# A change to a kernel

A Trainium2 kernel in raw Bass. Each change is traced through the code before it is run; then its result is given, and at the end why.

## The inputs

From the reference program:

~~~python
D_MODEL = 1024
BATCH = 1
SEQ = 512
DEPTH = 1
SSD_EXPAND = 2
D_INNER = SSD_EXPAND * D_MODEL
SSD_HEAD_DIM = 64
SSD_HEADS = D_INNER // SSD_HEAD_DIM
SSD_GROUPS = 8
SSD_STATE = 128
SSD_CONV = 5
SSD_CHUNK = 128
CONV_DIM = D_INNER + 2 * SSD_GROUPS * SSD_STATE
ATTN_HEAD_DIM = 64
ATTN_Q_HEADS = D_MODEL // ATTN_HEAD_DIM
ATTN_KV_HEADS = 4
ATTN_WIDTH = ATTN_Q_HEADS * ATTN_HEAD_DIM
KV_WIDTH = ATTN_KV_HEADS * ATTN_HEAD_DIM
WINDOW = 128
BLOCK = 128
N_BUCKETS = 32
MAX_DISTANCE = 128
D_FF = 4 * D_MODEL
EPS = 1e-6
IN_SPLITS = (D_INNER, CONV_DIM, 2 * SSD_HEADS, ATTN_WIDTH, KV_WIDTH, KV_WIDTH, 2 * D_MODEL)
N_IN = sum(IN_SPLITS)
N_MEM = 256
MIX_WIDTH = D_MODEL
M_HEADS = 4
M_WIDTH = MIX_WIDTH // 2
M_DV = M_WIDTH // M_HEADS
M_DK = M_DV // 2
CONV_K = 4
CHUNK = 64
F_BIAS_LO = 3.0
F_BIAS_HI = 6.0
A_HEADS = 4
A_DV = 128
A_WIDTH = A_HEADS * A_DV
Q_LORA = 256
KV_LORA = 128
NOPE_DIM = 128
ROPE_DIM = 64
A_QK = NOPE_DIM + ROPE_DIM
ROPE_THETA = 10000.0
X_HEADS = 4
def setup_inputs(seed=0):
    out = dict(first_inputs(seed))
    for name, value in second_inputs(seed + 1).items():
        if name != "x":
            out[name + "_2"] = value
    return out
def setup_inputs(seed=0):
    import zlib
    import numpy as np
    out = dict(_drawn_inputs(seed))
    spreads = {}
    factors = {'d_skip': 2.787,
     'attn_sink': 8.0,
     'norm_mix_g_2': 4.614,
     'conv_b_2': 7.895,
     'b_igate_2': 64.0,
     'm_out_g_2': 8.0,
     'cq_norm_g_2': 8.0,
     'ckv_norm_g_2': 6.325,
     'qk_norm_q_2': 8.0,
     'qk_norm_k_2': 8.0,
     'a_out_g_2': 7.409,
     'norm_x_g_2': 8.0,
     'norm_mem_g_2': 8.0,
     'xq_norm_g_2': 8.0,
     'xk_norm_g_2': 8.0,
     'norm_ffn_g_2': 4.51}
    for name, (base, spread) in spreads.items():
        noise = np.random.default_rng([zlib.crc32(name.encode()), seed]).standard_normal(out[name].shape)
        drawn = base * np.exp(spread * noise) if base else spread * noise
        out[name] = __import__('jax').numpy.asarray(drawn.astype(out[name].dtype))
    for name, factor in factors.items():
        out[name] = (out[name] * factor).astype(out[name].dtype)
    return out
~~~

## The kernel

This version passes the check below. Parts that the changes do not touch are left out, as marked.

~~~python
from contextlib import ExitStack
import numpy as np
import concourse.bass as bass
from concourse import mybir
F32 = mybir.dt.float32
F32R = mybir.dt.float32r
I32 = mybir.dt.int32
ALU = mybir.AluOpType
ACT = mybir.ActivationFunctionType
AX = mybir.AxisListType
P = 128
S = 512
T = S // P
D = 1024
DB = D // P
EPS = 1e-6
NEG = -1e30
D_INNER, GROUPS, STATE, HEADS, HD = 2048, 8, 128, 32, 64
R = HEADS // GROUPS
# ... lines 20 to 36 left out
ARENA = 10240
PIECES = 4
def build_program(nc, io, out):
    ctx = ExitStack()
    with ctx:
        def sb(name, shape, dt=F32):
            return ctx.enter_context(nc.sbuf_tensor(name, shape, dt))
        semaphores = {}
        def sem(name):
            if name not in semaphores:
                semaphores[name] = ctx.enter_context(nc.semaphore(name))
            return semaphores[name]
        table = sb("rel_table", [P, 16])
        warm = sb("warm", [P, 1])
        one = sb("one", [P, 1])
        lstat = sb("latent_stats", [P, 64])
        ident = sb("ident", [P, P])
# ... lines 54 to 59 stand in the diff
        h_hi = sb("h_hi", [P, DB, S], F32R)
        h_lo = sb("h_lo", [P, DB, S], F32R)
        with nc.sbuf_tensor("a_free_hi", [P, 16, S], F32) as a_free_hi, nc.sbuf_tensor("a_free_lo", [P, 16, S], F32) as a_free_lo:
            pass
# ... lines 64 to 75 stand in the diff
        mem_dram = nc.dram_tensor("mem_features_saved", [P, DB * N_MEM], F32)
        def A(off, n):
            return arena[:, off:off + n]
# ... lines 79 to 169 left out
        class Linear:
            made = []
# ... lines 172 to 184 left out
        def column_panels(w, c0, n, width=256):
# ... lines 186 to 198 left out
        L_ssd = []
# ... lines 200 to 280 left out
        def dve_link(ins):
            steps["dve"] += 1
            ins.then_inc(dve_steps, 1)
            nc.vector.wait_ge(dve_steps, steps["dve"])
        def counted(semaphore, before):
            return lambda k: (semaphore, before + k + 1)
        def pe_panel(pe, L, i, j0, X, koff=0, ntok=S, only=None, ready=None, ks=None):
# ... lines 288 to 293 left out
            for j, off in enumerate(L.offs):
# ... lines 295 to 297 left out
                bank = banks[(L.b0 + j0 * L.nb + j) % 4]
# ... lines 299 to 310 left out
        def pe_panel_rows(pe, L, i, X, ready, koff=0):
# ... lines 312 to 326 left out
        def pe_panel_with_root(pe, L, i):
            pe_panel(pe, L, i, i, h_x, only=0)
            root_sum_pe(pe)
# ... lines 330 to 336 stand in the diff
            pe.wait_ge(split_ready, L.p0 + i + 1)
            for j in range(T // 2):
                if only is not None and j != only:
                    continue
# ... lines 341 to 346 stand in the diff
                        for n, (a, b) in enumerate(((xh, wh), (xl, wh), (xh, wl))):
                            mm = pe.matmul(banks[blk % 4][:, t * width:(t + 1) * width], a[:, k, tok], b,
                                           start=(k == 0 and n == 0), stop=(k == L.kb - 1 and n == 2))
                mm.then_inc(acc_ready, 1)
        def pe_linear(pe, L, X, koff=0, ntok=S, ready=None):
# ... lines 352 to 360 left out
        def acc(L, b, p0=0, p1=P, n=S):
# ... lines 362 to 364 left out
        def preload(act, func):
# ... lines 366 to 368 left out
            act.activation(warm[:], one[:], func).then_inc(warmed, 1)
        h_x = (h_hi, h_lo)
# ... lines 371 to 374 left out
        def pe_to_features(pe, src, tiles, nb, ring=banks[4:8], ready=None, first=0):
# ... lines 376 to 385 left out
        def act_to_features(act, dst, d0, nb, gain, tiles, ring=banks[4:8], first=0):
# ... lines 387 to 393 left out
        def dve_to_features(dve, dst, d0, nb, gain, tiles, ring=banks[4:8], first=0):
# ... lines 395 to 420 left out
        def dve_row_stats(dve, n, width, per=1):
# ... lines 422 to 428 left out
            dve.tensor_scalar(var[:, 0:n], src, 1.0 / width, EPS, ALU.mult, ALU.add).then_inc(rs_var, 1)
# ... lines 430 to 500 left out
        def unscaled_act(act, gain, ready, dst=h_x, slow=False):
            for b in range(DB):
                act.wait_ge(*ready(b))
                act.activation(dst[0][:, b, :], xT[:, b, :], ACT.Copy, scale=colv(gain, b)).then_inc(nx_hi, 1)
# ... lines 505 to 513 left out
        def unscaled_dve(dve, gain, b, dst=h_x):
            dve.wait_ge(nx_hi, nx_n["hd"] + 1)
            nx_n["hd"] += 1
            dve.scalar_tensor_tensor(dst[1][:, b, :], xT[:, b, :], colv(gain, b), dst[0][:, b, :].bitcast(F32), ALU.mult, ALU.subtract).then_inc(nx_lo, 1)
# ... lines 518 to 521 left out
        def residual_dve(dve, L, dst, gain, beside=None):
# ... lines 523 to 559 left out
        def start_pe(pe):
            pe.wait_ge(x_scaled, T)
            for b in range(DB + 1):
                if b < DB:
                    pe_to_features(pe, XIN, T, b + 1, first=b)
                if b:
                    pe_panel(pe, L_dt, 0, 0, h_x, ready=counted(tp_free, 0), ks=range(b - 1, b))
        def start_act(act):
            preload(act, ACT.Sqrt)
            act_row_stats(act, [(XIN[:, t, :], XSQUARE[:, t, :]) for t in range(T)], T, x_landed)
        def start_scale_act(act):
# ... lines 571 to 576 stand in the diff
            for t in range(2):
                dve.tensor_scalar(XIN[:, t, :], XIN[:, t, :], rstd[:, t:t + 1], None, ALU.mult).then_inc(x_scaled, 1)
            dve.wait_ge(cols_ready, 1)
            dve_to_features(dve, h_x, 0, DB, gain_of("pre_mix"), T)
# ... lines 581 to 600 left out
        def act_evac(act, L, dst):
            for b in range(L.n * L.nb):
                act.wait_ge(acc_ready, L.b0 + b + 1)
                act.activation(dst(b), acc(L, b), ACT.Copy).then_inc(acc_free, 1)
        o = 0
        DTA = A(o, 256); o += 256
        ADT = A(o, 256); o += 256
        OUTD = A(o, 256); o += 256
# ... lines 609 to 615 stand in the diff
        d_c_h = "p (d c h) -> p d c h"
        def dt_stage_pe(pe):
            ssd_block_pe(pe, 0, 0)
# ... lines 619 to 621 left out
            mm.then_inc(dt_pe, 1)
            pe.wait_ge(cols_ready, 2)
            ssd_block_pe(pe, 0, 1)
            ssd_block_pe(pe, 0, 2)
            pe.wait_ge(dt_dve, 3)
            adt = ADT.rearrange(c_h, c=T)
            for n, m in enumerate((m_le[:], m_ge[:], m_gt[:].bitcast(F32), m_lt[:].bitcast(F32))):
# ... lines 629 to 634 stand in the diff
            act.activation(tmps[7][:, 0:64], colv("a_log", 0, 64), ACT.Exp).then_inc(dt_act, 1)
            act.wait_ge(dt_dve, 1)
            act.activation(tmps[2], tmps[1], ACT.Exp).then_inc(dt_act, 1)
            act.wait_ge(dt_dve, 2)
            act.activation(tmps[4], tmps[3], ACT.Ln).then_inc(dt_act, 1)
            act.wait_ge(dt_pe, 2)
            act.activation(OUTD, banks[5][:, 0:256], ACT.Exp).then_inc(dt_act, 1)
            act.activation(STW, banks[5][:, 256:512], ACT.Exp).then_inc(dt_act, 1)
# ... lines 643 to 646 left out
            act.drain().then_inc(dt_act, 1)
# ... lines 648 to 655 left out
        def dt_stage_dve(dve):
            v, nab, e, u, lnu, d1, m, ea = tmps
            dve.wait_ge(cols_ready, 2)
            dve.wait_ge(dt_pe, 1)
            bias = colv("dt_bias", 0, 64).unsqueeze(1).broadcast_to([P, T, 64])
            dve_link(dve.tensor_tensor(v.rearrange(c_h, c=T), banks[4][:, 0:256].rearrange(c_h, c=T), bias, ALU.add))
            dve.scalar_tensor_tensor(nab, v, -1.0, v, ALU.mult, ALU.min).then_inc(dt_dve, 1)
            dve.wait_ge(dt_act, 2)
            dve.tensor_scalar(u, e, 1.0, None, ALU.add).then_inc(dt_dve, 1)
            dve.wait_ge(dt_act, 3)
            dve.wait_ge(dt_dve, 2)
            softplus_tail(dve, e, u, lnu, d1, m, nab)
            dve_link(dve.scalar_tensor_tensor(DTA, v, 0.0, nab, ALU.max, ALU.add))
# ... lines 669 to 678 stand in the diff
            for d in range(2):
                dve.tensor_tensor(stw[:, d], stw[:, d], dtv[:, :, d, :], ALU.mult)
        PB = [A(SSD_O, 3072).rearrange("p (b s) -> p b s", b=6), A(SSD_O + 3072, 3072).rearrange("p (b s) -> p b s", b=6)]
# ... lines 682 to 692 stand in the diff
        XTOK = [last2[0].rearrange(t_f, t=T), xa[:, 0:1024].rearrange(t_f, t=T)]
        ZTOK = [last2[1].rearrange(t_f, t=T), xa[:, 1024:2048].rearrange(t_f, t=T)]
# ... lines 695 to 698 left out
        def both_states(n):
            return HS[:, n:6 - n:5 - 2 * n, :]
# ... lines 701 to 707 stand in the diff
        hp = "p (h f) -> p h f"
        def head(ap, d, c, g):
            return ap.rearrange(d_c_h, d=2, c=T)[:, d, c, g * R:(g + 1) * R]
        def head_c(ap, d, c, g):
            return ap.rearrange(c_h, c=T)[:, c, d * 32 + g * R:d * 32 + (g + 1) * R]
        def over(ap, n):
            return ap.unsqueeze(2).broadcast_to([P, R, n])
        def masked(m):
            return m[:].unsqueeze(1).broadcast_to([P, R, P])
        def ssd_block(L3, b):
            return L3[b // 2], b % 2
        def conv_center_act(act, g, b):
            L, j = ssd_block(L_ssd[g], b)
            cb = conv_column(g, b)
            act.wait_ge(acc_ready, L.b0 + j + 1)
            act.activation(PB[g % 2][:, b, :], acc(L, j), ACT.Identity, scale=colv(f"conv_w{CONV // 2}", cb),
                           bias=colv("conv_b", cb)).then_inc(conv_raw, 1)
        def conv_column(g, b):
            return (16 + g, 24 + g, 2 * g, 2 * g + 1)[b]
        def conv_dve(dve, g, b):
            L, j = ssd_block(L_ssd[g], b)
            src, dst = acc(L, j), PB[g % 2][:, b, :]
            dve.wait_ge(conv_raw, 4 * g + b + 1)
            mid = CONV // 2
            others = [k for k in range(CONV) if k != mid]
            for k in others:
                s = k - mid
                lo, hi = max(0, -s), S - max(0, s)
                ins = dve.scalar_tensor_tensor(dst[:, lo:hi], src[:, lo + s:hi + s], colv(f"conv_w{k}", conv_column(g, b)), dst[:, lo:hi],
                                               ALU.mult, ALU.add)
                if k != others[-1]:
                    dve_link(ins)
            ins.then_inc(acc_free, 1)
        def conv_act(act, g, b):
            L, j = ssd_block(L_ssd[g], b)
            dst = PB[g % 2][:, b, :]
            if b < 4:
                act.wait_ge(acc_free, L.b0 + j + 1)
                act.activation(dst, dst, ACT.Silu).then_inc(conv_done, 1)
# ... lines 747 to 749 left out
        TOK = ((0, 4), (2, 7), (3, 5))
        def tok_pe(pe, g, which):
            for n in which:
                b, bank = TOK[n]
                pe.wait_ge(conv_done, 4 * g + b + 1)
                if g and n < 2:
                    pe.wait_ge(w2_done, 4 * g)
# ... lines 757 to 761 left out
        def tok_act(act, g, which):
            x_ = XTOK[g % 2]
            dsts = (btok, x_[:, :, 0:128], x_[:, :, 128:256])
            for n in which:
                b, bank = TOK[n]
                act.wait_ge(gt_ready, 3 * g + n + 1)
                act.activation(dsts[n], banks[bank][:].rearrange(t_f, t=T), ACT.Copy).then_inc(gt_done, 1)
# ... lines 769 to 783 left out
        def states_pe(pe, g):
            pe.wait_ge(gt_done, 3 * g + 3)
            pe.wait_ge(xw_done, g + 1)
            for n in range(3):
                for d in range(2):
                    mm = pe.matmul(STATE_BANK[n][:, d * 256:(d + 1) * 256], btok[:, chunk_of(d, n), :], state(d, n), start=True, stop=True)
# ... lines 790 to 795 stand in the diff
                    dve.tensor_copy(both_states(0), src).then_inc(st_done, 1)
                    continue
                dve.wait_ge(st_done, 3 * g + n)
                kept = CHD[:, n, :, g * R:(g + 1) * R].unsqueeze(3).broadcast_to([P, 2, R, HD])
# ... lines 800 to 822 stand in the diff
            u = 4 * g + c
            pe.wait_ge(st_done, 3 * g + 3)
# ... lines 825 to 833 left out
            pe.wait_ge(w2_done, u + 1)
            for h in range(R):
# ... lines 836 to 844 stand in the diff
        def chunk_steps_pool(pool, g, c):
# ... lines 846 to 875 stand in the diff
            dve.wait_ge(df_exp, u + 1)
            dve.wait_ge(df_ready, 2 * u + 2)
            cb = banks[7][:, 0:128].unsqueeze(1).broadcast_to([P, R, P])
            dve_link(dve.tensor_tensor(banks[4][:].rearrange(hl, h=R), ex, cb, ALU.mult))
            dve.wait_ge(dm_done, u + 1)
            dve.tensor_tensor(EX, banks[4][:], DM, ALU.mult).then_inc(w2_done, 1)
        def chunk_out_dve(dve, g, c):
# ... lines 883 to 886 left out
            decay = OUTD.rearrange(d_c_h, d=2, c=T)[:, d0:d1, c, g * R:(g + 1) * R].unsqueeze(3).broadcast_to([P, d1 - d0, R, HD])
            dve.wait_ge(y_ready, u + 1)
            dve.wait_ge(acc_free, L_ssd[g][2].b0 + 2)
# ... lines 890 to 926 left out
        def gate_act(act, L, b, dst, c0):
            act.wait_ge(acc_ready, L.b0 + b + 1)
            act.activation(dst, acc(L, b), ACT.Sigmoid, bias=colv("b_gate", c0 + b)).then_inc(acc_free, 1)
        def attn_gate_act(act, b):
# ... lines 931 to 937 stand in the diff
                pe_panel(pe, L_gate_ssd, b // 2, b // 2, h_x, only=b % 2, ks=ks)
                return
            L, j = ssd_block(L_ssd[g], b)
            if b < 4:
                pe_panel(pe, L, 0, 0, h_x, only=j, ks=ks)
            else:
                pe_panel_tokens(pe, L, 0, 0, h_x, only=j)
# ... lines 945 to 966 stand in the diff
            pe.wait_ge(y_done, 4 * GROUPS)
            gnorm_pe(pe, GROUPS - 1)
            pe_panel(pe, L_ssd_out, 0, 0, a_x, ks=range(0, 2 * GROUPS - 2))
        HIGH_BY_ACT = list(range(L_ssd[1][1].p0, L_gate_ssd.p0)) + [L_attn[1][0].p0, L_attn[1][1].p0] + [L_mlp[0][0][0].p0 + 1, L_u.p0 + 1] + [L.p0 for L in (L_va, L_low, L_vb, *L_gate_m)] + [L_out2.p0 + 2, L_out2.p0 + 3] + list(range(L_kx.p0, L_vx.p0 + 2))
        high_by_act, low_by_dve = sem("high_by_act"), sem("low_by_dve")
        LOW_SHARED = [L_attn[1][0].p0, L_out2.p0 + 2]
        def split_low_dve(dve, panel):
            slot, half = panel % 2, slice(DB * P, DB * 2 * P)
            dve.wait_ge(high_by_act, HIGH_BY_ACT.index(panel) + 1)
            dve.tensor_tensor(w_lo[:, slot, half], raw[:, slot, half], w_hi[:, slot, half].bitcast(F32), ALU.subtract).then_inc(low_by_dve, 1)
        def split_high_act(act, L, i=0):
# ... lines 978 to 980 left out
            act.activation(w_hi[:, slot, 0:size], raw[:, slot, 0:size], ACT.Copy).then_inc(high_by_act, 1)
# ... lines 982 to 987 stand in the diff
            conv_act(act, 0, 4)
            for g in range(GROUPS):
                conv_act(act, g, 5)
                tok_act(act, g, (0, 1))
# ... lines 992 to 1000 stand in the diff
                        split_high_act(act, L_ssd[g + 1][2])
                    if g + 2 < GROUPS and c == 2:
                        split_high_act(act, L_ssd[g + 2][0])
                    if g and c == 0:
                        act_to_features(act, a_x, 2 * g - 2, 2, gnorm_gain(g - 1), T, GN_RING)
# ... lines 1006 to 1014 stand in the diff
                        preload(act, ACT.Exp)
            gate_act(act, L_gate_ssd, 5, SSD_GATE[5], 0)
            preload(act, ACT.Sqrt)
            gnorm_act(act, GROUPS - 1)
            for b in range(6, DB):
                gate_act(act, L_gate_ssd, b, SSD_GATE[b], 0)
            act_to_features(act, a_x, 2 * GROUPS - 2, 2, gnorm_gain(GROUPS - 1), T, GN_RING)
# ... lines 1022 to 1031 stand in the diff
                    if g and c == 0:
                        dve_to_features(dve, a_x, 2 * g - 2, 2, gnorm_gain(g - 1), T, GN_RING)
# ... lines 1034 to 1039 stand in the diff
        YS = A(0, 4096).rearrange("p (b s) -> p b s", b=8)
        mixed = sem("mixed")
# ... lines 1042 to 1091 left out
        def attn_pe(pe, units, mem, hooks=None):
            n0 = at_base["pe"]
            at_base["pe"] += len(units)
            def scores(u):
                n = n0 + u
                if n >= 2:
                    pe.wait_ge(at_m, n - 1)
                w = units[u]
                if "q_ready" in w:
                    pe.wait_ge(*w["q_ready"])
                for i, (qT, kT) in enumerate(w["q"]):
                    mm = pe.matmul(score_bank[n % 2][:, 0:w["n"]], qT, kT, start=(i == 0), stop=(i == len(w["q"]) - 1))
                mm.then_inc(at_s, 1)
# ... lines 1105 to 1195 left out
        br_ready, br_done = sem("br_ready"), sem("br_done")
# ... lines 1197 to 1200 left out
        def bias_act(act):
            act.wait_ge(br_ready, 1)
            act.activation(bias_row[0:16, :], banks[7][0:16, :], ACT.Copy, scale=8.0).then_inc(br_done, 1)
            act.wait_ge(br_done, 1)
# ... lines 1205 to 1221 left out
        def window_units():
            units = []
            for g in range(KV_HEADS):
                for r in range(REP):
                    h = g * REP + r
                    for n in range(T):
                        k0, k1 = max(0, n - 1) * P, min(T, n + 2) * P
                        j0 = k0 - (n - 1) * P
# ... lines 1230 to 1267 left out
        def window_q_act(act, g, b):
            L = L_attn[g][0]
            act.wait_ge(acc_ready, L.b0 + b + 1)
            for i, rows in enumerate(HALVES):
                act.activation(QS[g % 2][rows, 2 * b + i, :], acc(L, b)[rows], ACT.Copy).then_inc(wq_hi, 1)
# ... lines 1273 to 1374 left out
        def mix_act(act):
            for b in range(DB):
                act.wait_ge(mixed, b + 1)
                act.activation(a_hi[:, 8 + b, :], YS[:, b, :], ACT.Copy).then_inc(mix_hi, 1)
            act.wait_ge(mix_lo, DB)
            act.dma_start(XAGAIN, x_in).then_inc(x_loaded, 16)
            for i, gains in enumerate((io["qk_norm_q_2"], io["qk_norm_k_2"])):
                act.dma_start(m_ge[:, i * ROPE:(i + 1) * ROPE], gains[0, NOPE:A_QK].partition_broadcast(P)).then_inc(gains_loaded, 16)
# ... lines 1383 to 1391 left out
        def mix_dve(dve):
            def low(b):
                dve.wait_ge(mix_hi, b + 1)
                dve.tensor_tensor(a_lo[:, 8 + b, :], YS[:, b, :], a_hi[:, 8 + b, :].bitcast(F32), ALU.subtract).then_inc(mix_lo, 1)
# ... lines 1396 to 1428 left out
        def mlp_act(act, k):
            for half in range(2):
                L1, L2 = L_mlp[k][half]
                def high(b):
                    act.wait_ge(acc_free, L1.b0 + b + 1)
                    act.activation(a_hi[:, b, :], SQR[b % 2], ACT.Copy).then_inc(ml_hi, 1)
# ... lines 1435 to 1453 left out
        def mlp_dve(dve, k):
            for half in range(2):
                L1, L2 = L_mlp[k][half]
                n0 = 32 * k + 16 * half
                def low(b):
                    dve.wait_ge(ml_hi, n0 + b + 1)
                    dve.tensor_tensor(a_lo[:, b, :], SQR[b % 2], a_hi[:, b, :].bitcast(F32), ALU.subtract).then_inc(ml_lo, 1)
# ... lines 1461 to 1483 left out
        def split_act(act, src, d, n=S):
            sp_n["act"] += 1
            act.activation(a_hi[:, d, 0:n], src, ACT.Copy).then_inc(sp_hi, 1)
        def split_dve(dve, src, d, n=S):
            sp_n["dve"] += 1
            dve.wait_ge(sp_hi, sp_n["dve"])
            dve.tensor_tensor(a_lo[:, d, 0:n], src, a_hi[:, d, 0:n].bitcast(F32), ALU.subtract).then_inc(sp_lo, 1)
# ... lines 1491 to 1494 left out
        RING = [A(2048, 512), A(2560, 512)]
# ... lines 1496 to 1503 left out
        CONV_IN = [a_free_hi[:, b, :] for b in (13, 14, 5, 6)]
# ... lines 1505 to 1530 left out
        QN, KN = a_free_hi[:, 4:8, :], a_free_lo[:, 4:8, :]
# ... lines 1532 to 1536 left out
        ml = {k: sem("ms_" + k) for k in ("gates", "rows", "rows_in", "conv", "uc", "qk", "act", "dve", "pe", "arg", "exp", "w", "num", "out", "sq", "inverse", "padded", "bc", "head", "ss", "root")}
# ... lines 1538 to 1561 left out
        def rope_tables_act(act):
            act.wait_ge(lt["ang"], 1)
            k, c = A(2176, 128), A(2304, 128)
            for dst, src, sign in ((SINM, k, -1.0), (SINP, k, 1.0), (COS, c, 1.0)):
                act.activation(dst.rearrange("p t f -> p (t f)"), src, ACT.Sin, scale=sign).then_inc(lt["sin"], 1)
# ... lines 1567 to 1584 left out
        def conv_dve2(dve):
# ... lines 1586 to 1588 left out
            for b in range(5):
                if b < 4:
                    dst, src = RING[b % 2], CONV_IN[b]
# ... lines 1592 to 1629 left out
        def gate_rows_dve(dve):
# ... lines 1631 to 1633 left out
            zero = cmask[0:4, 0:1].broadcast_to([4, S])
# ... lines 1635 to 1646 left out
        def tokens_act(act, L, i, dst, func=ACT.Copy, width=None, only=None):
            width = width or L.w
# ... lines 1649 to 1690 left out
        def q_block_act(act, i):
            t, j = i // 2, i % 2
            bank = acc(L_uq, i, 0, P, 384)
# ... lines 1694 to 1744 left out
        def turn_pe(pe, f):
# ... lines 1746 to 1749 left out
            bank = turned_bank(f)
# ... lines 1751 to 1763 left out
        def turned_act(act, f):
            act.wait_ge(lt["turn"], f + 1)
            bank = turned_bank(f)
# ... lines 1767 to 1769 left out
            else:
                dst, gain, t = (QN, "qn", f) if f < 4 else (KN, "kn", f - 6)
# ... lines 1772 to 1784 left out
        def mlstm_pe(pe):
# ... lines 1786 to 1821 left out
            mm.then_inc(ml["rows"], 1)
# ... lines 1823 to 1857 left out
        def mlstm_num_pe(pe, h, part=range(T)):
# ... lines 1859 to 1869 left out
        def mlstm_bc_pe(pe, h):
# ... lines 1871 to 1874 left out
            pe.matmul(BC[h % 2][:], ident[:, h:h + 1].broadcast_to([P, P]), DECAY_ROWS, start=True, stop=True).then_inc(ml["bc"], 1)
        def mlstm_arg_dve(dve, h):
            dve.wait_ge(ml["bc"], h + 1)
            blocks = "p (t f) -> p t f"
            dve.tensor_tensor(MDIAG[h % 2].rearrange(blocks, t=T), BC[h % 2][:].rearrange(blocks, t=T),
                              MMASK.unsqueeze(1).broadcast_to([P, T, P]), ALU.add).then_inc(ml["arg"], 1)
# ... lines 1881 to 1890 left out
        def mlstm_act(act):
# ... lines 1892 to 1930 left out
            act.wait_ge(ml["rows"], 1)
# ... lines 1932 to 2022 left out
        def latent_units():
            units = []
            for h in range(A_HEADS):
                rows = slice(64 * (h % 2), 64 * (h % 2) + 64)
# ... lines 2027 to 2087 left out
        def heads_query_pool(pool):
# ... lines 2089 to 2091 left out
            for h in range(M_HEADS):
                rows = (m_lt[:, 64:65], m_gt[:, 63:64])[h % 2].bitcast(F32)
                pool.tensor_tensor(Q_PADDED[:, h, :], QM[:, h // 2, :], rows.broadcast_to([P, S]), ALU.mult).then_inc(ml["padded"], 1)
        def memory_pool(pool):
# ... lines 2096 to 2099 left out
            for k in parts:
                pool.tensor_tensor(h_hi[:, k, 0:N_MEM], memory[:, k], one[:].unsqueeze(2).broadcast_to([P, 2, N_MEM]), ALU.mult).then_inc(mem_hi, 1)
# ... lines 2102 to 2175 left out
        def key_act(act, i):
            bank = acc(L_kx, i)
            act.wait_ge(acc_ready, L_kx.b0 + i + 1)
            act.activation(XKT[:, :, i * 256:(i + 1) * 256], bank.rearrange("p (t f) -> p t f", t=X_TILES), ACT.Copy)
            act.activation(K_SQ[i], bank, ACT.Square).then_inc(acc_free, 1)
# ... lines 2181 to 2235 left out
        def cross_dve(dve):
            residual_dve(dve, L_out2, a_upper_x, "norm_x", lambda d: split_low_dve(d, L_out2.p0 + 2))
            t_h_f = "p t (h f) -> p t h f"
            for i in range(2):
                dve.wait_ge(acc_free, L_kx.b0 + i + 1)
                dve.tensor_reduce(lstat[:, 4 * i:4 * i + 4], K_SQ[i].rearrange("p (n f) -> p n f", f=X_HD), AX.X, ALU.add).then_inc(xk_red, 1)
# ... lines 2242 to 2247 left out
            for i in range(2):
                for b in (2 * i, 2 * i + 1):
                    dve.wait_ge(acc_free, L_qx.b0 + b + 1)
                    dve.tensor_reduce(lstat[:, 8 + 4 * b:12 + 4 * b], Q_SQ[b].rearrange("p (n f) -> p n f", f=X_HD), AX.X, ALU.add).then_inc(xq_red, 1)
# ... lines 2252 to 2269 left out
        def _(sp):
            cols_sync(sp, first_cols, first_cols_loaded)
            for L in Linear.made:
# ... lines 2273 to 2275 left out
                def load(i, j0):
# ... lines 2277 to 2280 left out
                    dst = raw[:, slot, 0:L.kb * L.w].rearrange("p (k n) -> p k n", k=L.kb)
                    if L.pieces:
                        for at, k, width, c, n, src in L.pieces:
                            part = raw[:, slot, at:at + k * width].rearrange("p (k n) -> p k n", k=k)[:, :, c:c + n]
                            sp.dma_start(part, src).then_inc(raw_landed[slot], 16)
                    elif L.parts == 1:
                        sp.dma_start(dst, L.src(i)).then_inc(raw_landed[slot], 16)
                    else:
                        for half, src in enumerate(L.src(i)):
                            n = L.w // 2
                            sp.dma_start(dst[:, :, half * n:(half + 1) * n], src).then_inc(raw_landed[slot], 16)
# ... lines 2292 to 2299 left out
        def _(pool):
# ... lines 2301 to 2309 left out
            pool.affine_select(out=cmask[:, 384:512], in_=cmask[:, 384:512], compare_op=ALU.is_ge, fill=NEG, base=0,
                               pattern=[[-1, P]], channel_multiplier=1).then_inc(const_made, 1)
            pool.wait_ge(const_made, N_CONST - 2)
            for m, src in ((m_gt, GT), (m_lt, LT)):
# ... lines 2314 to 2321 stand in the diff
                for n, first in enumerate((L_mlp[0][0][0], L_u)):
                    if panel == first.p0 + 2:
                        post_pool(pool, n)
                if panel == L_if.p0:
                    rope_gains_pool(pool)
            def split(idx, slot, size, landed, free):
# ... lines 2328 to 2337 left out
                for k in range(0 if by_act else PIECES):
                    part = slice(k * n, (k + 1) * n)
                    pool.tensor_tensor(w_hi[:, slot, part], raw[:, slot, part], one[:].broadcast_to([P, n]), ALU.mult).then_inc(split_hi, 1)
                shared = isinstance(idx, int) and idx in LOW_SHARED
                for k in range(PIECES // 2 if shared else PIECES):
                    part = slice(k * n, (k + 1) * n)
# ... lines 2344 to 2400 left out
            finish_act(act)
# ... lines 2402 to 2407 stand in the diff
            ssd_stage_dve(dve)
# ... lines 2409 to 2459 left out
    return {"onehot": onehot, "rope_inv": (np.float32(1.0) / np.float32(10000.0) ** step).astype(np.float32)}
# ... lines 2461 to 2467 stand in the diff
        arrays[f"in_{name}"] = a
        io[name] = nc.dram_tensor(f"in_{name}", a.shape, mybir.dt.from_np(a.dtype), kind="ExternalInput").ap()
    out = nc.dram_tensor("out_x", (1, S, D), F32, kind="ExternalOutput").ap()
# ... lines 2471 to 2473 left out
~~~

## The check

Each version is built for the chip and then run in the instruction-level simulator with its race detector on. The run must end, and the outputs must be finite and agree with the reference within bounds. A version can fail by a data race, a semaphore race, a deadlock, NaN or inf, wrong values, a read of memory that it has not written, or a refusal by the build. The simulator fills memory that was never written with NaN and refuses most reads of bytes that still belong to an earlier tile.

## Change 1, to the kernel above

~~~diff
--- before.py
+++ after.py
@@ -54,6 +54,7 @@
         m_le = sb("m_le", [P, P])
         m_ge = sb("m_ge", [P, P])
         cmask = sb("cmask", [P, S])
+        pick = sb("pick", [P, 44])
         raw = sb("w_raw", [P, 2, 2048])
         w_hi = sb("w_hi", [P, 2, 2048], F32R)
         w_lo = sb("w_lo", [P, 2, 2048], F32R)
@@ -64,12 +65,15 @@
         a_hi = sb("a_hi", [P, 16, S], F32R)
         a_lo = sb("a_lo", [P, 16, S], F32R)
         xT = sb("x_features", [P, DB, S])
+        with nc.sbuf_tensor("arena_rounded", [P, ARENA], F32R) as arena_rounded:
+            pass
         arena = sb("arena", [P, ARENA])
         banks = [ctx.enter_context(nc.psum_tensor(f"bank{i}", [P, 512], F32)) for i in range(8)]
         m_gt = sb("m_gt", [P, P], F32R)
         m_lt = sb("m_lt", [P, P], F32R)
         cols = sb("cols", [P, 624])
         small = sb("small", [P, 128])
+        moving = sb("decay_moving", [P, 2 * T - 1, S], F32R)
         ones = one[:].broadcast_to([P, P])
         bias_row_dram = nc.dram_tensor("bias_row", [16, 512], F32)
         bias_dram = nc.dram_tensor("bias_rows", [P + 1, 16, 512], F32)
@@ -330,7 +334,7 @@
             pe_panel(pe, L, i, i, h_x, only=1, ks=range(0, 4))
             root_row_pe(pe)
             pe_panel(pe, L, i, i, h_x, only=1, ks=range(4, DB))
-        def pe_panel_tokens(pe, L, i, j0, X, only=None, width=None):
+        def pe_panel_tokens(pe, L, i, j0, X, only=None, width=None, between=None):
             xh, xl = X
             slot = (L.p0 + j0) % 2
             width = width or L.w
@@ -341,6 +345,8 @@
                 blk = L.b0 + i * L.nb + j
                 pe.wait_ge(acc_free, blk - 3)
                 for t in range(2):
+                    if t and between:
+                        between()
                     tok = slice((2 * j + t) * P, (2 * j + t + 1) * P)
                     for k in range(L.kb):
                         wh, wl = (w[:, slot, k * width:(k + 1) * width] for w in (w_hi, w_lo))
@@ -571,6 +577,12 @@
             act.wait_ge(x_rstd, 1)
             for t in range(2, T):
                 act.activation(XIN[:, t, :], XIN[:, t, :], ACT.Copy, scale=rstd[:, t:t + 1]).then_inc(x_scaled, 1)
+        PICK_J, PICK_G, PICK_RG = pick[:, 0:R], pick[:, R:R + GROUPS], pick[:, 12:44]
+        pick_made = sem("pick_made")
+        def picks_dve(dve):
+            dve.tensor_reduce(PICK_J, ident[:].rearrange("p (m j) -> p j m", j=R), AX.X, ALU.add)
+            dve_link(dve.tensor_reduce(PICK_RG, ident[:].rearrange("p (m j) -> p m j", j=R), AX.X, ALU.add))
+            dve.tensor_reduce(PICK_G, PICK_RG.rearrange("p (r g) -> p g r", g=GROUPS), AX.X, ALU.add).then_inc(pick_made, 1)
         def start_dve(dve):
             dve_row_stats(dve, T, D)
             dve.drain().then_inc(x_rstd, 1)
@@ -609,7 +621,8 @@
         STW = A(o, 256); o += 256
         CHD = A(o, 256).rearrange("p (n d h) -> p n d h", n=T, d=2); o += 256
         SSD_O = o
-        adt_split, dt_dve, dt_act, dt_pe = sem("adt_split"), sem("dt_dve"), sem("dt_act"), sem("dt_pe")
+        dt_dve, dt_act, dt_pe = sem("dt_dve"), sem("dt_act"), sem("dt_pe")
+        cs_ready, cs_hi, cs_lo = sem("cs_ready"), sem("cs_hi"), sem("cs_lo")
         dtT = A(SSD_O, 512)
         tmps = [A(SSD_O + 512 + 256 * i, 256) for i in range(8)]
         c_h = "p (c h) -> p c h"
@@ -629,6 +642,12 @@
                 d = n % 2
                 pe.matmul(banks[5][:, n * 128:(n + 1) * 128], m, adt[:, :, d * 32:d * 32 + 32], start=True, stop=True)
             pe.matmul(banks[6][:, 0:256], ones[:], ADT, start=True, stop=True).then_inc(dt_pe, 1)
+            pe.wait_ge(br_done, 1)
+            for d, m in enumerate((m_le, m_ge)):
+                pe.wait_ge(adt_rows, d + 1)
+                for c in range(T):
+                    mm = pe.matmul(CS_BANK[d][:, c * P:(c + 1) * P], ADT_ROWS[d][:, c * P:(c + 1) * P], m[:], start=True, stop=True)
+                mm.then_inc(cs_ready, 1)
         def dt_stage_act(act):
             act.wait_ge(acc_ready, L_dt.b0 + 1)
             act.activation(dtT[0:64, :], acc(L_dt, 0, 0, 64), ACT.Copy).then_inc(acc_free, 1)
@@ -669,10 +688,9 @@
             ab = ea[:, 0:64].unsqueeze(1).broadcast_to([P, T, 64])
             dve.scalar_tensor_tensor(ADT.rearrange(c_h, c=T), DTA.rearrange(c_h, c=T), -1.0, ab, ALU.mult, ALU.mult).then_inc(dt_dve, 1)
             dve.wait_ge(dt_dve, 3)
-            rounded = a_hi[:, 10, 0:256]
-            dve_link(dve.tensor_copy(rounded, ADT))
-            dve.tensor_copy(ADT_HI, rounded.bitcast(F32))
-            dve.tensor_tensor(ADT_LO, ADT, rounded.bitcast(F32), ALU.subtract).then_inc(adt_split, 2)
+            for d in range(2):
+                rows = ADT.rearrange(c_h, c=T)[:, :, d * 32:d * 32 + 32].unsqueeze(2).broadcast_to([P, T, 4, 32])
+                dve.tensor_copy(ADT_ROWS[d].rearrange("p (c r h) -> p c r h", c=T, r=4), rows).then_inc(adt_rows, 1)
             dve.wait_ge(dt_act, 5)
             dtv = DTA.rearrange("p (c d h) -> p c d h", c=T, d=2)
             stw = STW.rearrange(d_c_h, d=2, c=T)
@@ -682,11 +700,43 @@
         o = SSD_O + 6144
         RF, RB, EX, DM = (A(o + 512 * i, 512) for i in range(4))
         o += 2048
-        ADT_HI, ADT_LO, ADT_BOTH = A(o, 256), A(o + 256, 256), A(o, 512); o += 512
-        DECAYS = [[t[:, b + i, :] for t in (a_hi, a_lo) for b in (10, 12)] for i in range(2)]
-        FAST = GROUPS - 2
-        def masks_made(u):
-            return 4 * min(u + 1, FAST * T) + 2 * max(0, u + 1 - FAST * T)
+        RB_AT = o - 3 * 512
+        BACK = A(o, 512); o += 512
+        ADT_ROWS, adt_rows = [PB[1][:, d, :] for d in range(2)], sem("adt_rows")
+        CS_BANK = (banks[4], banks[7])
+        CS_T, CS_S = [a_lo[:, 12 + d, :] for d in range(2)], [a_hi[:, 12 + d, :] for d in range(2)]
+        STILL = [[arena_rounded[:, SSD_O + 3072 * i + (4 + d) * 512:SSD_O + 3072 * i + (5 + d) * 512] for d in range(2)] for i in range(2)]
+        mv_made, st_made, cs_set, dm_back, dm_min = sem("mv_made"), sem("st_made"), sem("cs_set"), sem("dm_back"), sem("dm_min")
+        def moving_of(c, d):
+            n = 2 * c + d
+            return moving[:, n, :] if n < 2 * T - 1 else arena_rounded[:, RB_AT:RB_AT + 512]
+        def sums_set_pool(pool):
+            pool.memset(a_free_lo[:, 12:14, :], -1.0).then_inc(cs_set, 1)
+            pool.memset(a_free_hi[:, 12:14, :], 1.0).then_inc(cs_set, 1)
+        def sums_high_act(act):
+            act.wait_ge(cs_set, 2)
+            for d in range(2):
+                act.wait_ge(cs_ready, d + 1)
+                act.activation(CS_T[d][0:64], CS_BANK[d][0:64], ACT.Copy)
+                act.activation(CS_S[d][64:128], CS_BANK[d][64:128], ACT.Copy).then_inc(cs_hi, 1)
+        def sums_low_dve(dve):
+            for d in range(2):
+                dve.wait_ge(cs_hi, d + 1)
+                for part, rows in ((CS_T[d], slice(32, 64)), (CS_S[d], slice(96, 128))):
+                    ins = dve.tensor_tensor(part[rows], CS_BANK[d][rows], part[rows].bitcast(F32), ALU.subtract)
+                ins.then_inc(cs_lo, 1)
+        def moving_pool(pool, g, c):
+            for d in range(2):
+                sums = CS_T[d].bitcast(F32)[:, c * P:(c + 1) * P].unsqueeze(1).broadcast_to([P, R, P])
+                pool.tensor_tensor(moving_of(c, d).rearrange("p (h l) -> p h l", h=R), sums, over(PICK_J, P), ALU.mult).then_inc(mv_made, 1)
+        def still_pool(pool, g, c):
+            if g == 0:
+                pool.wait_ge(pick_made, 1)
+                pool.wait_ge(cs_lo, 2)
+            if g >= 2:
+                pool.wait_ge(df_ready, 8 * (g - 2) + 7)
+            for d in range(2):
+                pool.tensor_tensor(STILL[g % 2][d], CS_S[d].bitcast(F32), PICK_G[:, g:g + 1].broadcast_to([P, S]), ALU.mult).then_inc(st_made, 1)
         assert o <= ARENA, o
         t_f = "p (t f) -> p t f"
         last2 = [t[:, 14:16, :].rearrange("p b s -> p (b s)") for t in (a_free_hi, a_free_lo)]
@@ -701,7 +751,7 @@
         conv_raw, conv_done = sem("conv_raw"), sem("conv_done")
         st_ready, st_done, xw_done = sem("st_ready"), sem("st_done"), sem("xw_done")
         gt_ready, gt_done = sem("gt_ready"), sem("gt_done")
-        df_ready, df_exp, w2_done, r_done = sem("df_ready"), sem("df_exp"), sem("w2_done"), sem("r_done")
+        df_ready, df_exp, w2_done = sem("df_ready"), sem("df_exp"), sem("w2_done")
         dm_part, dm_done = sem("dm_part"), sem("dm_done")
         y_ready, y_done = sem("y_ready"), sem("y_done")
         hl = "p (h l) -> p h l"
@@ -790,6 +840,8 @@
                 mm.then_inc(st_ready, 1)
         def states_dve(dve, g):
             for n in range(3):
+                if n == 2:
+                    chunk_least_dve(dve, g, 0)
                 dve.wait_ge(st_ready, 3 * g + n + 1)
                 src = STATE_BANK[n][:].rearrange("p (d f) -> p d f", d=2)
                 if n == 0:
@@ -800,23 +852,22 @@
                 d_h_f = "p d (h f) -> p d h f"
                 dve_link(dve.tensor_tensor(both_states(n).rearrange(d_h_f, h=R), both_states(n - 1).rearrange(d_h_f, h=R), kept, ALU.mult))
                 dve.tensor_tensor(both_states(n), both_states(n), src, ALU.add).then_inc(st_done, 1)
-        def chunk_scores_pe(pe, g, c):
+        def chunk_decay_pe(pe, g, c):
             u = 4 * g + c
-            pe.wait_ge(r_done, masks_made(u))
+            pe.wait_ge(st_made, 2 * g + 2)
+            if g == 0:
+                pe.wait_ge(mv_made, 2 * c + 2)
             if c == 0:
                 pe.wait_ge(gt_done, 3 * g + 3)
+                pe.wait_ge(st_done, 3 * g + 1)
             else:
                 pe.wait_ge(w2_done, u)
-            if g < FAST:
-                pairs = [(m[:], DECAYS[u % 2][2 * d + i]) for d, m in enumerate((m_gt, m_lt)) for i in range(2)]
-            else:
-                pairs = [(m_gt[:].bitcast(F32), RF), (m_lt[:].bitcast(F32), RB)]
-            for i, (m, decay) in enumerate(pairs):
-                mm = pe.matmul(banks[4][:], m, decay, start=(i == 0), stop=(i == len(pairs) - 1))
+            for d, bank in enumerate((banks[4], banks[7])):
+                mm = pe.matmul(bank[:], STILL[g % 2][d][:, c * P:(c + 1) * P], moving_of(c, d), start=True, stop=True)
             mm.then_inc(df_ready, 1)
-            if c == 0:
-                pe.wait_ge(st_done, 3 * g + 1)
+        def chunk_scores_pe(pe, g, c):
             sl = slice(c * P, (c + 1) * P)
+            pe.wait_ge(dm_back, 4 * g + c + 1)
             pe.wait_ge(conv_done, 4 * g + 2)
             pe.matmul(banks[7][:, 0:128], PB[g % 2][:, 0, sl], PB[g % 2][:, 1, sl], start=True, stop=True).then_inc(df_ready, 1)
         def chunk_out_pe(pe, g, c):
@@ -836,9 +887,13 @@
                 mm = pe.matmul(banks[5][:, h * HD:(h + 1) * HD], EX.rearrange(hl, h=R)[:, h, :], XTOK[g % 2][:, c, h * HD:(h + 1) * HD],
                                start=True, stop=True)
             mm.then_inc(y_ready, 1)
+        def chunk_back_act(act, g, c):
+            u = 4 * g + c
+            act.wait_ge(df_ready, 2 * u + 1)
+            act.activation(BACK, banks[7][:], ACT.Copy).then_inc(dm_back, 1)
         def chunk_act(act, g, c):
             u = 4 * g + c
-            act.wait_ge(df_ready, 2 * u + 1)
+            act.wait_ge(dm_min, u + 1)
             if u >= 1:
                 act.wait_ge(y_ready, u)
             act.activation(EX, banks[4][:], ACT.Exp).then_inc(df_exp, 1)
@@ -846,30 +901,23 @@
             u = 4 * g + c
             if u >= 1:
                 pool.wait_ge(w2_done, u)
-            forward, backward = DM, RF if g < FAST else ADT_BOTH
+            forward, backward = DM, RF
             for dst, m, d in ((forward, m_le, 0), (backward, m_ge, 1)):
                 pool.tensor_tensor(dst.rearrange(hl, h=R), masked(m), over(head_c(DTA, d, c, g), P), ALU.mult).then_inc(dm_part, 1)
             pool.wait_ge(dm_part, 2 * u + 2)
             pool.tensor_tensor(DM, forward, backward, ALU.add).then_inc(dm_done, 1)
-        def chunk_masks_pool(pool, g, c):
-            u = 4 * g + c
-            before = u - (2 if g < FAST else 1)
-            if before >= 0:
-                pool.wait_ge(df_ready, 2 * before + 1)
-            if u == 0:
-                pool.wait_ge(adt_split, 2)
-            if u == FAST * T:
-                pool.wait_ge(dm_done, u)
-            for d, m in enumerate((m_le, m_ge)):
-                made = ((DECAYS[u % 2][2 * d], ADT_HI), (DECAYS[u % 2][2 * d + 1], ADT_LO)) if g < FAST else (((RF, RB)[d], ADT),)
-                for dst, src in made:
-                    pool.tensor_tensor(dst.rearrange(hl, h=R), masked(m), over(head_c(src, d, c, g), P), ALU.mult).then_inc(r_done, 1)
-        masks_before = {}
+        sums_before = {L_ssd[0][2].p0: [(sums_set_pool,)]}
         for g in range(GROUPS):
             p = L_ssd[g][2].p0
-            for k, make, c in ((2, chunk_masks_pool, 0), (3, chunk_steps_pool, 0), (3, chunk_masks_pool, 1), (4, chunk_steps_pool, 1),
-                               (4, chunk_masks_pool, 2), (4, chunk_steps_pool, 2), (4, chunk_masks_pool, 3), (5, chunk_steps_pool, 3)):
-                masks_before.setdefault(p + k, []).append((make, g, c))
+            for k, make, c in ((2, still_pool, 0), (3, chunk_steps_pool, 0), (4, chunk_steps_pool, 1), (4, chunk_steps_pool, 2), (5, chunk_steps_pool, 3)):
+                sums_before.setdefault(p + k, []).append((make, g, c))
+            if g == 0:
+                for c, k in enumerate((2, 3, 4, 4)):
+                    sums_before[p + k].append((moving_pool, g, c))
+        def chunk_least_dve(dve, g, c):
+            u = 4 * g + c
+            dve.wait_ge(dm_back, u + 1)
+            dve.tensor_tensor(banks[4][:], banks[4][:], BACK, ALU.min).then_inc(dm_min, 1)
         def chunk_weights_dve(dve, g, c):
             u = 4 * g + c
             ex = EX.rearrange(hl, h=R)
@@ -931,7 +979,7 @@
             gate_act(act, L_gate_attn[b], 0, ATTN_GATE[b], DB + b)
         START_BLOCKS = (0, 1)
         PE_BLOCKS = ((2,), (3,), (4,), (5,))
-        CONV_BLOCKS = ((0,), (1,), (2,), (3,))
+        CONV_BLOCKS = ((), (1,), (2,), (3,))
         SILU_BLOCKS = ((0,), (1,), (2,), (3, 4))
         def ssd_block_pe(pe, g, b, ks=None):
             if g == GROUPS:
@@ -945,22 +993,29 @@
         def ssd_stage_pe(pe):
             for b in range(3, 6):
                 ssd_block_pe(pe, 0, b)
+            pe.wait_ge(cs_lo, 2)
             for g in range(GROUPS):
                 tok_pe(pe, g, (0, 1))
                 ssd_block_pe(pe, g + 1, START_BLOCKS[0])
                 tok_pe(pe, g, (2,))
                 ssd_block_pe(pe, g + 1, START_BLOCKS[1])
                 states_pe(pe, g)
+                chunk_decay_pe(pe, g, 0)
                 for c in range(T):
-                    chunk_scores_pe(pe, g, c)
                     for b in PE_BLOCKS[c]:
+                        scores = lambda g=g, c=c: chunk_scores_pe(pe, g, c)
+                        if b >= 4 and g + 1 < GROUPS:
+                            L, j = ssd_block(L_ssd[g + 1], b)
+                            pe_panel_tokens(pe, L, 0, 0, h_x, only=j, between=scores)
+                            continue
+                        ssd_block_pe(pe, g + 1, b, range(0, 4))
+                        scores()
                         if g and c == 0:
-                            ssd_block_pe(pe, g + 1, b, range(0, 3))
                             pe.wait_ge(st_done, 3 * g + 3)
                             gnorm_pe(pe, g - 1)
-                            ssd_block_pe(pe, g + 1, b, range(3, DB))
-                        else:
-                            ssd_block_pe(pe, g + 1, b)
+                        ssd_block_pe(pe, g + 1, b, range(4, DB))
+                    if c + 1 < T:
+                        chunk_decay_pe(pe, g, c + 1)
                     chunk_out_pe(pe, g, c)
             for b in range(6, DB):
                 ssd_block_pe(pe, GROUPS, b)
@@ -982,6 +1037,8 @@
         def ssd_stage_act(act):
             for b in range(4):
                 conv_center_act(act, 0, b)
+                if b == 1:
+                    sums_high_act(act)
                 if b:
                     conv_act(act, 0, b - 1)
             conv_act(act, 0, 3)
@@ -992,9 +1049,12 @@
                 if g + 1 < GROUPS:
                     split_high_act(act, L_ssd[g + 1][1])
                 tok_act(act, g, (2,))
+                if g + 1 < GROUPS:
+                    conv_center_act(act, g + 1, 0)
                 preload(act, ACT.Sqrt if g else ACT.Exp)
                 if g:
                     gnorm_act(act, g - 1)
+                chunk_back_act(act, g, 0)
                 for c in range(T):
                     chunk_act(act, g, c)
                     if g + 1 < GROUPS and c == 0:
@@ -1006,9 +1066,13 @@
                     if g + 1 < GROUPS:
                         for b in CONV_BLOCKS[c]:
                             conv_center_act(act, g + 1, b)
+                        if c + 1 < T:
+                            chunk_back_act(act, g, c + 1)
                         for b in SILU_BLOCKS[c]:
                             conv_act(act, g + 1, b)
                     else:
+                        if c + 1 < T:
+                            chunk_back_act(act, g, c + 1)
                         for b in SILU_BLOCKS[c]:
                             gate_act(act, L_gate_ssd, b, SSD_GATE[b], 0)
                     if c + 1 < T:
@@ -1022,10 +1086,14 @@
         def ssd_stage_dve(dve):
             for b in range(4):
                 conv_dve(dve, 0, b)
+                if b == 1:
+                    sums_low_dve(dve)
             for g in range(GROUPS):
                 state_inputs_dve(dve, g)
                 if g:
                     gnorm_dve(dve, g - 1)
+                if g + 1 < GROUPS:
+                    conv_dve(dve, g + 1, 0)
                 states_dve(dve, g)
                 for c in range(T):
                     chunk_weights_dve(dve, g, c)
@@ -1034,6 +1102,8 @@
                     if g + 1 < GROUPS:
                         for b in CONV_BLOCKS[c]:
                             conv_dve(dve, g + 1, b)
+                    if c + 1 < T:
+                        chunk_least_dve(dve, g, c + 1)
                     chunk_out_dve(dve, g, c)
             gnorm_dve(dve, GROUPS - 1)
             dve_to_features(dve, a_x, 2 * GROUPS - 2, 2, gnorm_gain(GROUPS - 1), T, GN_RING)
@@ -2314,8 +2384,8 @@
                 pool.tensor_tensor(m[:], src, one[:].broadcast_to([P, P]), ALU.mult).then_inc(const_made, 1)
             pool.wait_ge(const_made, N_CONST)
             def beside(panel):
-                for make, g, c in masks_before.get(panel, ()):
-                    make(pool, g, c)
+                for make, *at in sums_before.get(panel, ()):
+                    make(pool, *at)
                 if panel == L_out2.p0:
                     heads_query_pool(pool)
                     memory_pool(pool)
@@ -2402,6 +2472,7 @@
         @block.vector
         def _(dve):
             dve.wait_ge(const_made, N_CONST)
+            picks_dve(dve)
             start_dve(dve)
             dt_stage_dve(dve)
             stage_end(dve, "dve")
@@ -2461,7 +2532,7 @@
 def kernel(**inputs):
     import concourse.bacc as bacc
     from concourse.bass_utils import run_bass_kernel_spmd
-    nc = bacc.Bacc("TRN2", target_bir_lowering=False, num_devices=1)
+    nc = bacc.Bacc("TRN2", target_bir_lowering=False, num_devices=1, dynamic_dma_scratch_size=1024)
     arrays, io = {}, {}
     for name, a in {**inputs, **constants()}.items():
         a = np.ascontiguousarray(a)
~~~

### Trace

1. The hunks in order.
- `pick` [P,44], `arena_rounded` (F32R alias of `arena`), `moving` [P,7,512] F32R: new SBUF.
- `pe_panel_tokens`: a `between` hook before t=1.
- `picks_dve`: fills `pick`; semaphore `pick_made`.
- `adt_split`, `r_done` removed; `cs_*`, `adt_rows`, `mv_made`, `st_made`, `dm_back`, `dm_min` added.
- `dt_stage_pe`: eight matmuls into `CS_BANK` (banks 4, 7).
- `dt_stage_dve`: copies ADT into `ADT_ROWS` = PB[1] blocks 0, 1.
- `BACK`, `CS_T`, `CS_S`, `STILL`, `moving_of`, four producers.
- `states_dve` calls `chunk_least_dve` at n=2.
- `chunk_decay_pe` split from `chunk_scores_pe`; `chunk_back_act` new; `chunk_act` waits on `dm_min`.
- `chunk_masks_pool` replaced by `sums_before`.
- Conv block 0 moved earlier on ScalarE and VectorE; PE order changed.
- `dynamic_dma_scratch_size=1024`.

2. Space per partition. raw, w_hi, w_lo 49152; h_hi, h_lo 32768; a_hi, a_lo 65536; xT 16384; arena 40960; sum 204800. The two freed aliases add nothing. Small tensors: table 64, warm 4, one 4, lstat 256, five [P,P] masks 2560, cmask 2048, cols 2496, small 512: 7944. Old total 212744, under about 208 KiB (229376 less the 16384 of scratch). New: + 176 + 7·512·4 = 14336 gives 227256, against about 228,200 of the 229376 with the 1024-byte scratch. It fits by about 900 bytes. How the builder pads and treats the smaller scratch is not printed.

3. Do the new values match? PICK_J[p,j] = [p%4=j]; PICK_RG[p,m] = [p//4=m]; PICK_G[p,g] = [(p//4)%8=g]. In `ADT_ROWS`, column r·32+h holds head h, so output row p of `CS_BANK` is the cumulative sum of head p%32 = 4g+j. CS_T rows 0–31 hold high, 32–63 low, 64–127 hold −1; CS_S rows 0–63 hold 1, 64–95 high, 96–127 low. The product gives cs[l] − cs[s] for head 4g+j in each direction. With ADT ≤ 0, for s<l the forward value is ≤ 0 and the backward value ≥ 0, reversed for s>l, so `ALU.min` selects the live one. The algebra holds and Exp sees no positive argument of size.

4. Does `ADT_ROWS` overwrite `tmps`? Relative to SSD_O, dtT and tmps end at 512 + 8·256 = 2560; PB[1] starts at 3072. No overlap. `RB_AT` = o − 1536 with o = SSD_O + 8192 is SSD_O + 6656, which is RB. With RF as the only `backward`, the chunk steps leave RB alone. n = 7 (c=3, d=1) lands there, n = 0..6 in `moving`.

5. Are banks 4 and 7 free for the cumulative sums? Bank 4 is last read by the `dve_link` add into `v`, before `dt_dve` reaches 3, which PE waits for. Bank 7's read in `bias_act` is covered by `pe.wait_ge(br_done, 1)`. Where `bias_act` is called is left out. Later PE writes to banks 4, 7, 5 in `tok_pe` follow `pe.wait_ge(cs_lo, 2)`, which follows `cs_hi` = 2. Closed.

6. ScalarE and VectorE on `CS_BANK`: `cs_hi` d+1 is attached to the second Copy of d, and VectorE reads bank d after it while ScalarE reads the other bank. `act.wait_ge(cs_set, 2)` orders both memsets first. The subtracts start both SBUF operands at partition 32 or 96, with one PSUM input. The memset rows that stay (−1, 1) are written under the names `a_free_lo`/`a_free_hi` and read under `a_lo`/`a_hi`. The bytes are written, but whether the simulator accepts the change of name is not shown. `STILL` and RB under `arena_rounded` are written and read under one name.

7. Pool order for g=0: at p+2 `still_pool` (waits `pick_made` 1, `cs_lo` 2), then `moving_pool` c=0; p+3 steps 0, moving 1; p+4 steps 1, steps 2, moving 2, moving 3. Can this lock? steps 2 waits `w2_done` ≥ 2, needing decay c=1, which needs `mv_made` ≥ 4, made at p+3. Decay c=2 needs `mv_made` ≥ 6, which follows steps 2. No cycle appears. PE waits 2c+2 = 2, 4, 6, 8, and `st_made` 2g+2 up to 16, matching two increments per call.

8. When may `still_pool` overwrite STILL[g%2]? `df_ready` counts decay u as 2u+1 and scores as 2u+2. The last reader is decay of g−2, c=3: u = 4(g−2)+3, count 8(g−2)+7. For g=2 that is 7, for g=7 it is 47; the wait matches. STILL[0] starts at offset 2048 + 0 of PB[0], blocks 4 and 5, which are offsets 2048..3072 and cover tmps[6] and tmps[7]. Those are read in the dt stage; `cs_lo` is incremented on VectorE after `stage_end`. Does `conv_act` with b = 4, 5 write PB block b? It forms `dst = PB[g % 2][:, b, :]`, but its branch for b ≥ 4 is left out; those blocks run as token panels and ZTOK exists.

9. Chunk chain on banks 4 and 7. Decay c>0 waits `w2_done` ≥ u, after weights of u−1 have read both banks. At c=0 it waits `gt_done` 3g+3 (tok reads of 4, 7, 5) and `st_done` 3g+1. Previously the `st_done` wait guarded bank 7 only; now it precedes both. If STATE_BANK[1] or [2] were bank 4 the old code would have raced as well, since it wrote bank 4 before any `st_done` wait. ScalarE copies bank 7 (`df_ready` 2u+1), scores overwrite it after `dm_back` u+1. VectorE min on bank 4 waits `dm_back`; Exp waits `dm_min`; the weights multiply into bank 4 waits `df_exp`.

10. Is `BACK` overwritten while min u−1 reads it? Copy u waits `df_ready` 2u+1. For c>0 decay u follows `w2_done` u, which follows `df_exp` u, which follows `dm_min` u. For c=0, `chunk_act` u−1 earlier on ScalarE waited `dm_min` ≥ u. Ordered.

11. `chunk_least_dve` at n=2 sits before `st_done` 3g+3. It needs decay c=0, needing only `st_done` 3g+1 and the pool. PE waits `st_done` 3g+3 after `scores()`. ScalarE reaches `chunk_back_act` after `conv_center_act(g+1, 0)` (PE block 0 already issued) and `gnorm_act(g−1)`; `gnorm_dve` precedes `states_dve`, and `gnorm_pe` comes later as before. No circular wait is visible.

12. The moved `conv_center_act(act, g + 1, 0)` writes PB[(g+1)%2] block 0, last read by scores of g−1. It follows `tok_act` waits on `gt_ready`, raised by later PE instructions; matmuls complete in program order by the Trainium skill, "TensorE: Matmul & The Clock Gate". At g=0 the same order covers the `ADT_ROWS` reads. `acc_free` keeps its order: block 0 freed by VectorE before block 1, after ScalarE freed blocks 4, 5 of g. `conv_dve` has no wait tying its increment to ScalarE's block 5 increment except `conv_raw`, raised later on ScalarE's in-order queue, which suffices.

13. `scores()` lands mid-accumulation of banks 0–3 but writes bank 7 with its own `start=True`, so no has_written bits are shared.

14. Weighing. No printed line yields a certain fault. The riskiest new access is the decay matmul into banks 4 and 7, closed by `pe.wait_ge(w2_done, u)` and, at c=0, by the `gt_done` and `st_done` waits. Open points are the aliased names, F32R operands produced by a memset, the margin of about 900 bytes and hidden bank assignments. A pass is the forecast, with a race or build refusal next.

Verdict before the run: it passes the check (chance of passing: 57 in 100).

### Result

The version read memory that it had not written, or went out of bounds.

~~~text
RuntimeError: Attempt to read data for sbuf tensor a_hi (id: 22) accessed memory that's potentially conflicting with
  - a_free_hi (line 63, 
~~~

## Trying a fix

Step 6 left this open. The message, cut after `(line 63, `, names `a_hi` and `a_free_hi`: `still_pool` reads `CS_S` rows 0-63, memset under `a_free_hi`. `CS_T` rows 64-127 repeat it. Both constants need writers under the reading names; ScalarE already writes beside them in F32R.

~~~diff
--- before.py
+++ after.py
@@ -707,15 +707,13 @@
         CS_T, CS_S = [a_lo[:, 12 + d, :] for d in range(2)], [a_hi[:, 12 + d, :] for d in range(2)]
         STILL = [[arena_rounded[:, SSD_O + 3072 * i + (4 + d) * 512:SSD_O + 3072 * i + (5 + d) * 512] for d in range(2)] for i in range(2)]
-        mv_made, st_made, cs_set, dm_back, dm_min = sem("mv_made"), sem("st_made"), sem("cs_set"), sem("dm_back"), sem("dm_min")
+        mv_made, st_made, dm_back, dm_min = sem("mv_made"), sem("st_made"), sem("dm_back"), sem("dm_min")
         def moving_of(c, d):
             n = 2 * c + d
             return moving[:, n, :] if n < 2 * T - 1 else arena_rounded[:, RB_AT:RB_AT + 512]
-        def sums_set_pool(pool):
-            pool.memset(a_free_lo[:, 12:14, :], -1.0).then_inc(cs_set, 1)
-            pool.memset(a_free_hi[:, 12:14, :], 1.0).then_inc(cs_set, 1)
         def sums_high_act(act):
-            act.wait_ge(cs_set, 2)
             for d in range(2):
                 act.wait_ge(cs_ready, d + 1)
+                act.activation(CS_T[d][64:128], one[64:128, 0:1].broadcast_to([64, S]), ACT.Copy, scale=-1.0)
+                act.activation(CS_S[d][0:64], one[0:64, 0:1].broadcast_to([64, S]), ACT.Copy)
                 act.activation(CS_T[d][0:64], CS_BANK[d][0:64], ACT.Copy)
                 act.activation(CS_S[d][64:128], CS_BANK[d][64:128], ACT.Copy).then_inc(cs_hi, 1)
@@ -907,5 +905,5 @@
             pool.wait_ge(dm_part, 2 * u + 2)
             pool.tensor_tensor(DM, forward, backward, ALU.add).then_inc(dm_done, 1)
-        sums_before = {L_ssd[0][2].p0: [(sums_set_pool,)]}
+        sums_before = {}
         for g in range(GROUPS):
             p = L_ssd[g][2].p0
~~~

Every row of `CS_T` and `CS_S` is now written through `a_lo` or `a_hi`. The constants precede the Copy that raises `cs_hi`, and Pool waits for `cs_lo` 2, so four extra ScalarE writes need no new semaphore. Space does not change. The remaining risks are a fault further on in the new chunk chain, hidden until now, and earlier users of blocks 12 and 13 on left-out lines. A pass is somewhat likelier than not. Chance of passing: 64 in 100.

The patched version passed the check.

The run confirms that both constants pass under the readers' names; neither half was tested alone. The failing version already wrote the same values to the same bytes in order, so the patch likely only quiets the check, and it was not run on a chip. It gives up preparing the constants on GpSimd ahead of the sums: ScalarE now writes them after `cs_ready`. No other such place shows in the printed lines.

## Why change 1 failed

The check's rule decides: most reads of bytes that still belong to an earlier tile are refused, even at the same address, and `still_pool`'s read of `CS_S` is one of them. Before the change, GpSimd wrote all 128 rows of each `DECAYS` block under the names that PE then read.

By the code, the bytes were written and ordered through `cs_set`, `cs_hi` and `cs_lo`.

The trace in hindsight. Step 6 reached the fault and left it open: "The bytes are written, but whether the simulator accepts the change of name is not shown." The stated check already answers that, and the partly rewritten rows make the refusal certain on every schedule. Step 14's "No printed line yields a certain fault" is therefore false. It listed "the aliased names" as an open point, yet ranked the decay matmul as riskiest and did not name a refused read among the likely failures. Its "F32R operands produced by a memset" do not exist: the decay matmul reads `STILL` and `moving_of(c, d)`, both written by `pool.tensor_tensor`, which reads the memset constants through `bitcast(F32)`. Step 1's "four producers" is a miscount: the hunk defines five, `sums_set_pool`, `sums_high_act`, `sums_low_dve`, `moving_pool` and `still_pool`. The patched version keeps the values and the chunk chain and passes.

The counts in steps 2, 4, 7 and 8 recount correctly from the printed lines.

To carry over. When a change writes bytes that two tensors share, such as `a_free_hi` and `a_hi`, check that every byte a later instruction reads was last written through the tensor the reader uses; a partial overwrite leaves the other bytes with the first writer's tensor, and the simulator refuses most such reads.
